# A change to a kernel

A Trainium2 kernel in raw Bass. Each change is traced through the code before it is run; then its result is given, and at the end why.

## The inputs

From the reference program:

~~~python
D_MODEL = 2048
BATCH = 1
SEQ = 256
DEPTH = 2
N_A_LAYERS = DEPTH // 2
N_B_LAYERS = DEPTH - N_A_LAYERS
RMS_EPS = 1e-6
E_A = D_MODEL
POOL_WINDOWS = (2, 4, 8, 16)
N_POOL_GROUPS = len(POOL_WINDOWS)
POOL_GROUP_DIM = E_A // N_POOL_GROUPS
HEAD_DIM = 128
HEADS_PER_GROUP = D_MODEL // HEAD_DIM
DILATED_PAIRS = ((128, 1), (512, 4), (2048, 16))
N_DIL_GROUPS = len(DILATED_PAIRS)
E_B = HEADS_PER_GROUP * HEAD_DIM
ROPE_THETA = 10000.0
NEG_INF = -1e30
N_A_LAYERS_2 = DEPTH // 2
N_B_LAYERS_2 = DEPTH - N_A_LAYERS_2
GM_WIDTH = 2 * D_MODEL
GM_GROUPS = 16
GM_GROUP_DIM = GM_WIDTH // GM_GROUPS
CHUNK = 128
N_HEADS = 16
QK_NOPE_DIM = 128
QK_ROPE_DIM = 64
V_HEAD_DIM = 128
Q_LORA_RANK = 512
KV_LORA_RANK = 512
ATTN_WIDTH = N_HEADS * V_HEAD_DIM
Q_BLOCK = 128
EPS = 1e-6
_drawn_inputs = setup_inputs
def setup_inputs(seed=0):
    out = dict(first_inputs(seed))
    for name, value in second_inputs(seed + 1).items():
        if name != "x":
            out[name + "_2"] = value
    return out
def setup_inputs(seed=0):
    import zlib
    import numpy as np
    out = dict(_drawn_inputs(seed))
    spreads = {}
    factors = {'norm_kv': 3.822,
     'norm_b': 3.725,
     'ada_b_2': 3.884,
     'norm_g_2': 8.0,
     'a_ln_g_2': 8.0,
     'a_ln_b_2': 8.0,
     'a_b_s_2': 3.958,
     'kv_ada_b_2': 8.0,
     'kv_norm_g_2': 8.0,
     'kv_g_kva_2': 23.758,
     'kv_g_kn_2': 24.285,
     'kv_g_kr_2': 27.996,
     'b_g_qa_2': 8.0,
     'b_g_qn_2': 26.569,
     'b_g_qr_2': 30.241}
    for name, (base, spread) in spreads.items():
        noise = np.random.default_rng([zlib.crc32(name.encode()), seed]).standard_normal(out[name].shape)
        drawn = base * np.exp(spread * noise) if base else spread * noise
        out[name] = __import__('jax').numpy.asarray(drawn.astype(out[name].dtype))
    for name, factor in factors.items():
        out[name] = (out[name] * factor).astype(out[name].dtype)
    return out
~~~

## The kernel

This version passes the check below. Parts that the changes do not touch are left out, as marked.

~~~python
from contextlib import ExitStack
import concourse.bass as bass
from concourse import mybir
ALU = mybir.AluOpType
ACT = mybir.ActivationFunctionType
AX_X = mybir.AxisListType.X
F32 = mybir.dt.float32
F32R = mybir.dt.float32r
P = 128
D = 2048
S = 256
NT = S // P
NB = 512
KC = D // P
CPU = 4
EPS = 1e-6
NEG = -1e30
# ... lines 18 to 24 left out
PRODUCTS = [
    ("in_a", 8, NB, 4), ("grp", 4, NB, 1), ("out_a", 4, NB, 4), ("kv", 8, NB, 4),
    ("in_b", 16, NB, 4), ("out_b", 4, NB, 4), ("in_v", 8, NB, 4), ("in_uz", 16, NB, 4),
# ... lines 28 to 34 stand in the diff
    at, out = 0, {}
    for name, n in table:
        out[name] = at
        at += n
    return out
BLOCK0 = starts([(name, n) for name, n, _, _ in PRODUCTS])
UNIT0 = starts([(name, n * u) for name, n, _, u in PRODUCTS])
# ... lines 42 to 49 stand in the diff
    if UNIT0["uq"] <= n < UNIT0["z_uq"] or (UNIT0["z_uq"] <= n < UNIT0["out_q"] and (n - UNIT0["z_uq"]) % 6 in (2, 5)):
        return 2 * QW
# ... lines 52 to 58 stand in the diff
              9: [("weigh", 2)], 10: [("turn", 3)], 11: [("weigh", 3)]}
def uses_of(head_steps):
    k, out = 0, {}
# ... lines 62 to 84 left out
ADA0 = {"in_a": 0, "out_a": 4, "kv": 6, "in_b": 10, "out_b": 14, "in_v": 16, "in_uz": 20, "out_g": 28}
# ... lines 86 to 98 left out
NTAB = 769
class Chain:
    def __init__(self, eng, sem):
        self.eng, self.sem, self.base, self.n = eng, sem, 0, 0
# ... lines 103 to 107 left out
class Loop:
# ... lines 109 to 118 left out
    def __exit__(self, *exc):
        if self.chain is not None and exc[0] is None:
            assert self.chain.n == self.steps, f"the loop makes {self.chain.n} steps, not {self.steps}"
            self.chain.base, self.chain.n = 0, self.before + self.times * self.steps
        return self.ctx.__exit__(*exc)
def peeled(eng, times, body, chain=None, steps=0):
# ... lines 125 to 131 stand in the diff
        def sem(name):
            return ctx.enter_context(nc.semaphore(name))
        res = sb("res", [P, NT, D])
        side = sb("side", [P, NT, D])
        side_flat = side[:].rearrange("p t n -> p (t n)")
        xa = [sb("xa_hi", [P, KC, S], F32R), sb("xa_lo", [P, KC, S], F32R)]
        xb = [sb("xb_hi", [P, KC, S], F32R), sb("xb_lo", [P, KC, S], F32R)]
        raw = [sb(f"raw{i}", [P, CPU * NB]) for i in range(2)]
        w_hi = [sb(f"w_hi{i}", [P, CPU * NB], F32R) for i in range(2)]
        w_lo = [sb(f"w_lo{i}", [P, CPU * NB], F32R) for i in range(2)]
        ada_raw = [sb(f"ada_raw{i}", [P, 2 * NB]) for i in range(2)]
        wide = sb("wide", [P, 2 * NT * D])
        keys = wide[:, 0:16 * S].rearrange("p (h s) -> p h s", h=16)
        keys_flat = wide[:, 0:16 * S]
# ... lines 146 to 151 stand in the diff
        rot = ubuf_flat[:, 768:1024]
        small = sb("small", [P, 768])
        soft0, probs_t, tmp = small[:, 0:384], small[:, 384:768], small[:, 0:NB]
# ... lines 155 to 158 left out
        tab = sb("tab", [P, NTAB])
# ... lines 160 to 165 left out
        silu_row = sb("silu_row", [P, D])
# ... lines 167 to 187 left out
        def at_(a, start, n):
            return a[:, start:start + n] if isinstance(start, int) else a[:, bass.ds(start, n)]
        def v(name, c=0, n=1):
# ... lines 191 to 198 stand in the diff
        gain_ready, root_row = sem("gain_ready"), sem("root_row")
        weighted, squared = sem("weighted"), sem("squared")
        gated = sem("gated")
# ... lines 202 to 205 left out
        hi_done, lo_done, half_used = sem("hi_done"), sem("lo_done"), sem("half_used")
# ... lines 207 to 219 left out
        c_in, c_ready, roped = sem("c_in"), sem("c_ready"), sem("roped")
# ... lines 221 to 232 left out
        spilled, reloaded = sem("spilled"), sem("reloaded")
        held = nc.dram_tensor("held", [S, D], F32, kind="Internal").ap().rearrange("(t p) n -> p t n", p=P)
        gate_rows = nc.dram_tensor("gate_rows", [2, D], F32, kind="Internal").ap()
# ... lines 236 to 247 stand in the diff
                    sp.wait_ge(lo_done, 2 * (n0 - 2) + 2 + 2 * step * j)
                sp.dma_start(raw[n0 % 2][:], src).then_inc(raw_in[n0 % 2], 16)
            def load_ada(m0, step=0, j=0):
                if m0 >= 2:
                    sp.wait_ge(ada_steps, m0 - 1 + step * j)
# ... lines 253 to 286 stand in the diff
                    load_unit(UNIT0["out_a"] + 4 + i, 2, j)
                    load_ada(m0 + i, 2, j)
            n0, m0 = UNIT0["in_b"] + 4, 8 * ADA0["in_b"] + 2
            for j, table in enumerate(ADA_STEPS):
                for q in range(SET_UNITS if j < 4 else GATE_UNITS):
                    load_unit(n0)
# ... lines 293 to 300 left out
            n0, m0 = n0 + 14, m0 + 14
# ... lines 302 to 308 left out
            n0, m0 = UNIT0["out_g"] + 4, 8 * ADA0["out_g"] + 2
            sp.dma_start(mask[:, 0:640], rope_2).then_inc(mask_in, 16)
# ... lines 311 to 318 left out
            while n0 < UNIT0["in_q"]:
                sp.wait_ge(lo_done, 2 * (n0 - 2) + 2)
                dst, src = (a.rearrange("p (i n) -> p i n", i=2)[:, :, 0:CPU // 2 * width(n0)] for a in (raw[n0 % 2][:], units[n0]))
                sp.dma_start(dst, src).then_inc(raw_in[n0 % 2], 16)
# ... lines 323 to 327 left out
            for j in range(3):
                sp.wait_ge(res_ready, 8 + j + 1)
                sp.dma_start(out.rearrange("(t p) n -> p t n", p=P)[:, :, j * NB:(j + 1) * NB],
                             res[:, :, j * NB:(j + 1) * NB]).then_inc(stored, 16)
            for t in range(NT):
                sp.wait_ge(res_ready if t else last_added, 8 + 4 if t else 2)
                sp.dma_start(out[t * P:(t + 1) * P, 3 * NB:], res[:, t, 3 * NB:]).then_inc(stored, 16)
# ... lines 335 to 341 stand in the diff
            pool.wait_ge(squared, 2 * 4)
            pool.dma_start(rows[:], norm_row.to_broadcast([P, D])).then_inc(row_in, 16)
            with Loop(pool, 8) as j:
                pool.wait_ge(turned, TURN0["yg"])
                pool.wait_ge(ws_ready, 1 + j)
                pool.dma_start(ws_raw, spatial[bass.ds(j, 1)].rearrange("u p n -> (u p) n")).then_inc(ws_in, 16)
                pool.wait_ge(row_read, 4 + j)
                pool.dma_start(rows[:, 0:2 * NB], ln_rows[bass.ds(j, 1)].to_broadcast([P, 2 * NB])).then_inc(row_in, 16)
# ... lines 350 to 356 left out
            for i, g in enumerate((g_kr, g_qr)):
                pool.dma_start(g_rot[:, i, :], g.to_broadcast([P, RD])).then_inc(g_in, 16)
            load_gates(1, SMALL0["gate1"], res_ready, 8)
        @block.tensor
        def _(pe):
# ... lines 362 to 370 stand in the diff
                        qs=None, n0=None, then=None, b0=None, split=None, before=None, mid=None, by_tile=False, first=0, by_chunk=False, ahead_at=0,
                        ends=None, between=None, by_half=False, read=None, first_at=0):
                b0 = BLOCK0[name] + b if b0 is None else b0
                qs = range(units_of) if qs is None else qs
                ends = (0, CPU * units_of - 1) if ends is None else ends
                n0 = UNIT0[name] + b * units_of if n0 is None else UNIT0[name] + n0
                ps = [banks[2 * (b0 % 2) + t] for t in range(NT)]
                if qs[0] == 0:
                    pe.wait_ge(bank_free[b0 % 2], 2 * (b0 // 2) + 2 + bs * j)
                for n, q in enumerate(qs, n0):
                    slot = n % 2
# ... lines 382 to 387 stand in the diff
                        order.sort(key=lambda ct: (ct[0] // 2, ct[1]))
                    for cc, t in order:
                        c = CPU * q + cc
                        half, at = cc // 2, cc // 2 * HALF + cc % 2 * cols
                        if by_chunk and c < 2:
                            if t == 0:
# ... lines 394 to 399 stand in the diff
                        if read is not None and c == ends[0]:
                            pe.wait_ge(read, t + 1)
                        if first and c == first_at and t == 0:
                            pe.wait_ge(chunk_lo, first)
                        elif first_group is not None and (c % 2 == 0 or first and c == first_at + 1) and t == 0:
                            g = first_group + c // 2
                            if split is None:
                                pe.wait_ge(turn_free[g % 2], g // 2 + 2)
                            else:
# ... lines 409 to 414 stand in the diff
                            last.then_inc(half_used, 1)
                        elif by_tile and t == 0 and cc == CPU - 1:
                            last.then_inc(tile_done, 1)
                            if between is not None:
                                between()
                        if mid is not None and t == NT - 1:
# ... lines 421 to 425 left out
            def turn(g0, pieces, gs=0, j=0, wait=True):
                bank = turn_bank[g0 % 2]
                if wait:
                    await_turn_bank(g0, gs, j)
                for at, src in pieces:
                    n = src.shape[-1]
                    last = pe.transpose(bank[0:n, at:at + P], src, ident)
                last.then_inc(turned, 1)
            def tiles(src, at, chunks=2, width=P):
                return [(cc * S + t * P, src[:, t, at + cc * width:at + (cc + 1) * width])
                        for cc in range(chunks) for t in range(NT)]
# ... lines 437 to 439 left out
            def turn_gates(name):
                at = MOD0[name]
                pe.wait_ge(mod_ready, (at + KC) // 4)
                pe.transpose(use(SMALL0[name])[0:KC, 0:P], mod[:, at:at + KC], ident).then_inc(small_done, 1)
            def turn_probs(bank, ready, heads, tile1):
                pe.wait_ge(ready, heads)
                for i, src in enumerate((soft0[:, 0:P], tile1[:, 0:P], tile1[:, P:2 * P])):
                    last = pe.transpose(bank[:, i * P:(i + 1) * P], src, ident)
                last.then_inc(small_done, 1)
            def weigh(bank, k_probs, more, at):
                pe.wait_ge(small_free[k_probs % 2], k_probs // 2 + 2 + more)
                vals = [values[:, t, bass.ds(at, P)] for t in range(NT)]
                pe.matmul(bank[:, 0:P], probs_t[:, 0:P], vals[0], start=True, stop=True)
# ... lines 453 to 465 stand in the diff
                    pe.wait_ge(tab_in, 16)
                pe.wait_ge(bank_free[BLOCK0["in_a"] % 2], 4 + 2 * j)
# ... lines 468 to 485 left out
                        turn(TURN0["ya"] + 2 * (j - 1) + i, tiles(rbuf if j % 2 else ubuf, 2 * P * i))
# ... lines 487 to 491 left out
                        turn(TURN0["ya"] + 6 + i, tiles(ubuf, 2 * P * i))
# ... lines 493 to 495 left out
                turn(TURN0["xb"] + g, tiles(res, 2 * P * g))
# ... lines 497 to 500 left out
            for b in range(4):
                product("out_a", b, xa, first_group=None if b else TURN0["ya"],
                        then=turn_last_gated if b == 0 else lambda q: turn_residual(2 * b - 2 + q) if q < 2 else None)
            def kv(j, first):
                product("kv", 0, xb, bs=2, us=8, j=j, first_group=TURN0["xb"] if first else None,
                        then=turn_last_residual if first else None)
# ... lines 507 to 561 left out
            product("out_b", 0, xb, before=await_heads, then=lambda q: turn_heads(3) if q == 1 else None)
# ... lines 563 to 565 left out
                turn(TURN0["xg"] + g, tiles(res, 2 * P * g))
            for b in range(1, 4):
                product("out_b", b, xb, qs=range(3) if b == 3 else None,
                        then=lambda q: turn_sum(2 * b - 2 + q) if q < 2 else None)
            product("out_b", 3, xb, qs=(3,), n0=15, by_tile=True)
            def turn_by_tile(g0, src, at, ready, values):
                for i in range(2):
                    await_turn_bank(g0 + i)
                for t in range(NT):
                    pe.wait_ge(ready, values[t])
                    for i in range(2):
                        for cc in range(2):
                            cols = src[:, t, at + (2 * i + cc) * P:at + (2 * i + cc + 1) * P]
# ... lines 579 to 581 left out
            def turn_last(t):
                b0, g0 = BLOCK0["out_b"] + 3, TURN0["xg"] + 6
                pe.wait_ge(bank_free[b0 % 2], read_out(b0) - 1 + t)
                for i in range(2):
                    if t == 0:
                        await_turn_bank(g0 + i)
                    for cc in range(2):
                        cols = res[:, t, 3 * NB + (2 * i + cc) * P:3 * NB + (2 * i + cc + 1) * P]
# ... lines 590 to 624 left out
                        turn(TURN0["yg"] + i, tiles(yrows, 2 * P * i), 2, before)
# ... lines 626 to 654 left out
            for b in range(2):
                product("dkv", b, xb, cols=288, first_group=None if b else TURN0["xq"],
                        ahead=None if b else (TURN0["xq"], side), ahead_at=1, split=lambda g: 8 + g + 1, first=0 if b else 2)
# ... lines 658 to 692 left out
            def turn_queries(g, ready, j):
# ... lines 694 to 696 left out
                turn(g + 1, tiles(rbuf, 2 * P, 1), 6, j, wait=False)
# ... lines 698 to 734 left out
            def z_uq(j, before):
                for h in range(2):
                    product("z_uq", None, xa, b0=Z_BLOCK0 + 2, bs=2, us=6, j=j, qs=(2 * h, 2 * h + 1), n0=3 * h,
                            mid=first_queries if before is None else None,
                            then=lambda q: latent_step(3 * h + q, j, before))
# ... lines 740 to 751 left out
            product("out_q", 1, xb, b0=OUT_BLOCKS[1], qs=range(3), n0=3, mid=last_output,
                    then=lambda q: latent_step(3 + q, 3, 2) if q < 2 else None)
# ... lines 754 to 756 left out
            for b in range(2):
                product("out_q", b, xb, b0=OUT_BLOCKS[b], qs=(3,), n0=6 + b, before=await_outputs)
# ... lines 759 to 762 left out
        def _(act):
            steps = Chain(act, act_steps)
            def hi_half(n0, i, us=0, j=0):
                if i == 0:
                    act.wait_ge(raw_in[n0 % 2], 16 * (n0 // 2 + 1) + 8 * us * j)
                if n0 >= 2:
                    act.wait_ge(half_used, 2 * (n0 - 2) + i + 1 + 2 * us * j)
                act.activation(half_of(w_hi, n0, i), half_of(raw, n0, i), ACT.Copy).then_inc(hi_done, 1)
            def split_hi(n0, us=0, j=0):
                if n0 >= UNITS:
                    return
                for i in range(2):
                    hi_half(n0, i, us, j)
            def after(name, b, bs=0, us=0, j=0, units_of=4, skip=0):
                n0 = UNIT0[name] + b * units_of
                for q in range(skip, units_of):
                    split_hi(n0 + 2 + q, us, j)
                act.wait_ge(half_used, 2 * (n0 + units_of) + 2 * us * j)
                b0 = BLOCK0[name] + b
                return b0 % 2, [banks[2 * (b0 % 2) + t] for t in range(NT)]
# ... lines 783 to 786 left out
            def hi_of(g0, dst, scale=None, bias=None, gs=0, j=0):
                act.wait_ge(turned, g0 + 1 + gs * j)
                for cc in range(2):
                    src = turn_bank[g0 % 2][:, cc * S:(cc + 1) * S]
                    if bias is not None:
                        last = act.activation(dst(cc), src, ACT.Identity, bias=bias(cc), scale=scale(cc))
                    elif scale is not None:
                        last = act.activation(dst(cc), src, ACT.Copy, scale=scale(cc))
                    else:
                        last = act.activation(dst(cc), src, ACT.Copy)
                last.then_inc(hi_turned, 1)
# ... lines 798 to 836 left out
            def copy_probs(k0, ks=0, j=0):
                act.wait_ge(small_done, k0 + 1 + ks * j)
                act.activation(probs_t, small_bank[k0 % 2][:, 0:384], ACT.Copy).then_inc(small_free[k0 % 2], 1)
            def chunk(X, c):
                return X[0][:, c, :] if isinstance(c, int) else X[0][:, bass.ds(c, 1), :].rearrange("p c s -> p (c s)")
            def first_hi(i):
                act.wait_ge(first_in[i], 16)
                at = slice(i * NB, (i + 1) * NB)
                act.activation(w_hi[0][:, at], raw[0][:, at], ACT.Copy).then_inc(hi_done if i else first_hi_done, 1)
            def split_turned(unit, groups):
                for g in range(8):
                    groups(g)
                    if g == 5:
                        split_hi(unit + 2)
                    elif g == 7:
                        split_hi(unit + 3)
            act.dma_start(raw[0][:, 0:NB], units[0][:, 0:NB]).then_inc(first_in[0], 16)
            act.dma_start(vec[:, 0:KC], vectors[:, 0:KC]).then_inc(gain_in, 16)
# ... lines 855 to 883 stand in the diff
                    act.wait_ge(turned, TURN0["pool"] + 2 * j)
                else:
# ... lines 886 to 892 stand in the diff
                for i in range(2):
                    hi_of(TURN0["pool"] + i, lambda cc: chunk(xb, 4 * j + 2 * i + cc), gs=2, j=j)
            peeled(act, 4, in_a, steps)
            for j in range(4):
                only_split("grp", j, units_of=1)
# ... lines 898 to 901 left out
            def raw_group(g):
# ... lines 903 to 906 left out
                act.activation(side_flat[:, 2 * g * S:2 * (g + 1) * S], bank[:], ACT.Copy).then_inc(hi_turned, 1)
# ... lines 908 to 933 left out
            act.dma_start(held, res[:]).then_inc(spilled, 16)
            def kv(j, first):
                only_split("kv", 0, 8, j, skip=2 * first)
                par, ps = after("kv", 1, us=8, j=j)
                act.wait_ge(inv_ready, 2)
                for t in range(NT):
                    act.activation(at_(values[:, t, :], NB * j, NB), ps[t][:], ACT.Copy, scale=stat[:, 4 + t:5 + t])\
                        .then_inc(bank_free[par], 1)
# ... lines 942 to 955 left out
            def take_gate(b):
# ... lines 957 to 959 left out
                par = (GATE_BLOCK0 + b) % 2
                for t in range(NT):
                    act.activation(rbuf[:, t, :], banks[2 * par + t][:], ACT.Silu, scale=stat[:, 4 + t:5 + t])                        .then_inc(bank_free[par], 1)
# ... lines 963 to 999 left out
            def scaled_group(g):
                act.wait_ge(turned, TURN0["xg"] + g + 1)
# ... lines 1002 to 1006 left out
                last.then_inc(turn_free[(TURN0["xg"] + g) % 2], 1)
            for q in range(16):
                if q == 0:
                    act.wait_ge(gated, 4)
                    act.dma_start(res[:], held).then_inc(reloaded, 16)
# ... lines 1012 to 1052 left out
            for p, g in enumerate(GROUP_ORDER):
# ... lines 1054 to 1068 left out
                elif p == 2:
# ... lines 1070 to 1073 left out
                    act.activation(shift_sums[0], shift_sum, ACT.Copy).then_inc(shift_hi, 1)
# ... lines 1075 to 1096 left out
            def in_v(j, first):
                for b in range(2):
# ... lines 1099 to 1102 left out
                    par, ps = after("in_v", b, us=8, j=j, skip=4 * first * (b == 0))
# ... lines 1104 to 1119 left out
            def in_uz(j, before):
                par, ps = after("in_uz", 0, us=8, j=j)
# ... lines 1122 to 1128 left out
                par, ps = after("in_uz", 1, us=8, j=j)
# ... lines 1130 to 1169 left out
            for g in range(8):
# ... lines 1171 to 1173 left out
                act.activation(turned_rows(g), turn_bank[at % 2][:], ACT.Copy).then_inc(turn_free[at % 2], 1)
# ... lines 1175 to 1180 left out
            for q in range(4):
                split_hi(n0 + q)
                late_modulated(q)
                if q == 1:
                    act.wait_ge(half_used, 2 * n0)
                    par, ps = BLOCK0["dkv"] % 2, [banks[2 * (BLOCK0["dkv"] % 2) + t] for t in range(NT)]
                    for t in range(NT):
                        act.activation(ubuf[:, t, 0:288], ps[t][:, 0:288], ACT.Copy).then_inc(bank_free[par], 1)
# ... lines 1189 to 1193 left out
            par = (BLOCK0["dkv"] + 1) % 2
            ps = [banks[2 * par + t] for t in range(NT)]
            for t in range(NT):
                steps.did(act.activation(ubuf[:, t, 288:NB], ps[t][:, 0:224], ACT.Copy))
                act.activation(small[:, t * RD:(t + 1) * RD], ps[t][:, 224:288], ACT.Copy).then_inc(bank_free[par], 1)
# ... lines 1199 to 1207 left out
            par, ps = after("in_q", 0, skip=2)
            act.wait_ge(rows_split, 8 + 8)
            for t in range(NT):
                steps.did(act.activation(rbuf[:, t, :], ps[t][:], ACT.Copy))
                act.activation(junk[t], ps[t][:], ACT.Square, accum_out=stat[:, 18 + t:19 + t]).then_inc(bank_free[par], 1)
            act.wait_ge(bank_free[par], 2 * (BLOCK0["in_q"] // 2) + 4)
# ... lines 1214 to 1232 left out
            def ukv(b, j):
                par, ps = after("ukv", b, us=2, j=j, units_of=1)
                for t in range(NT):
# ... lines 1236 to 1241 left out
                    act.activation(rbuf[:, t, b * S:(b + 1) * S].rearrange("p (h n) -> p h n", h=2),
                                   src[:, :, 0, :], ACT.Copy).then_inc(bank_free[par], 1)
                b0 = BLOCK0["ukv"] + b
                act.wait_ge(bank_free[par], 2 * (b0 // 2) + 4 + 2 * j)
# ... lines 1246 to 1265 left out
            def queries(b0, n, freed, bs=0, us=0, gs=0, j=0):
                act.wait_ge(half_used, 2 * (n + 1) + 2 * us * j)
                act.wait_ge(turned, freed + gs * j)
                par = b0 % 2
                for t in range(NT):
# ... lines 1271 to 1273 left out
                    act.activation(rbuf[:, t, 2 * P:2 * P + 2 * RD].rearrange("p (h n) -> p h n", h=2),
                                   src[:, :, P:QW], ACT.Copy).then_inc(bank_free[par], 1)
                act.wait_ge(bank_free[par], read_out(b0) + bs * j)
# ... lines 1277 to 1339 left out
        def _(dve):
            steps = Chain(dve, dve_steps)
            def lo_half(n0, i, us=0, j=0):
                dve.wait_ge(hi_done, 2 * n0 + i + 1 + 2 * us * j)
                dve.tensor_tensor(half_of(w_lo, n0, i), half_of(raw, n0, i), half_of(w_hi, n0, i), ALU.subtract)\
                    .then_inc(lo_done, 1)
            def split_lo(n0, us=0, j=0):
                if n0 >= UNITS:
                    return
                for i in range(2):
                    lo_half(n0, i, us, j)
# ... lines 1351 to 1357 stand in the diff
                dve.tensor_tensor_reduce(out=ada_raw[m0 % 2][:], in0=ada_raw[m0 % 2][:],
                                         in1=silu_row[:, m0 % 2 * 2 * NB:(m0 % 2 + 1) * 2 * NB], scale=1.0,
                                         scalar=ada_acc[:, c:c + 1] if m0 % 2 else 0.0, op0=ALU.mult, op1=ALU.add,
                                         accum_out=ada_acc[:, c:c + 1]).then_inc(ada_steps, 1)
            def splits(name, b, us=0, j=0, units_of=4, ada=None, ms=8, then=None, skip=0):
                n0 = UNIT0[name] + b * units_of
                for q in range(skip, units_of):
                    split_lo(n0 + 2 + q, us, j)
                    if ada is not None:
                        add_ada(ada + q, ms, j)
                    if then is not None and q in then:
                        then[q]()
            def after(name, b, us=0, j=0, units_of=4, ada=None, ms=8, then=None, skip=0):
                splits(name, b, us, j, units_of, ada, ms, then, skip)
                n0 = UNIT0[name] + b * units_of
                dve.wait_ge(half_used, 2 * (n0 + units_of) + 2 * us * j)
                b0 = BLOCK0[name] + b
                return b0 % 2, [banks[2 * (b0 % 2) + t] for t in range(NT)]
            def take_ada(a0, as_=1, j=0):
                dve.wait_ge(ada_steps, 8 * a0 + 8 + 8 * as_ * j)
                dve.tensor_tensor(mod[:, bass.ds(4 * a0 + 4 * as_ * j, 4)], ada_acc[:],
                                  vec[:, bass.ds(VEC0["ada_b"] + 4 * a0 + 4 * as_ * j, 4)], ALU.add)\
                    .then_inc(mod_ready, 1)
            def chunk(X, i, c):
                return X[i][:, c, :] if isinstance(c, int) else X[i][:, bass.ds(c, 1), :].rearrange("p c s -> p (c s)")
            def lo_of(g0, X, c0, hi_count, scale=None, shift=None, free=True, gs=0, hs=0, j=0):
                dve.wait_ge(hi_turned, hi_count + hs * j)
                if shift is not None:
                    for cc in range(2):
                        steps.did(dve.tensor_scalar(tmp[:, cc * S:(cc + 1) * S], chunk(X, 0, c0 + cc), -1.0, shift(cc),
                                                    ALU.mult, ALU.add))
                    steps.wait()
                for cc in range(2):
                    src, hi, lo = turn_bank[g0 % 2][:, cc * S:(cc + 1) * S], chunk(X, 0, c0 + cc), chunk(X, 1, c0 + cc)
                    if shift is not None:
                        ins = dve.scalar_tensor_tensor(out=lo, in0=src, scalar=scale(cc), in1=tmp[:, cc * S:(cc + 1) * S],
                                                       op0=ALU.mult, op1=ALU.add)
                    elif scale is not None:
                        ins = dve.scalar_tensor_tensor(out=lo, in0=src, scalar=scale(cc), in1=hi,
                                                       op0=ALU.mult, op1=ALU.subtract)
                    else:
                        ins = dve.tensor_tensor(lo, src, hi, ALU.subtract)
                    if cc == 1 and free:
                        ins.then_inc(turn_free[g0 % 2], 1)
                    elif shift is not None:
                        steps.did(ins)
                if shift is not None:
                    if free:
                        dve.wait_ge(turn_free[g0 % 2], g0 // 2 + 2 + gs // 2 * j)
                    steps.wait()
# ... lines 1408 to 1423 left out
            def more_rows(b):
                at = slice(b * NB, (b + 1) * NB)
                for t in range(NT):
                    dve.tensor_scalar(side[:, t, at], res[:, t, at], stat[:, 4 + t:5 + t], None, ALU.mult).then_inc(rows_begun, 1)
            def rope(ps, b0, bs=0, j=0, pieces=tuple((t, at) for t in range(NT) for at in (0, S))):
                free = bank_free[b0 % 2]
                h2 = HD // 2
                for t, at in pieces:
# ... lines 1432 to 1439 left out
                    if at:
                        ins.then_inc(free, 1)
                        dve.wait_ge(free, read_out(b0) - 1 + t + bs * j)
# ... lines 1443 to 1451 left out
            def add_gated(b0, gates, blocks, at):
# ... lines 1453 to 1459 left out
                for t in range(NT):
                    cols = at_(res[:, t, :], at, NB)
                    last = dve.tensor_tensor(cols, cols, rbuf[:, t, :], ALU.add)
                last.then_inc(res_ready, 1)
            def add_last_out():
                n0, m0, b0 = UNIT0["out_g"] + 28, 8 * ADA0["out_g"] + 28, BLOCK0["out_g"] + 7
# ... lines 1466 to 1487 left out
            def first_lo(i):
                dve.wait_ge(hi_done if i else first_hi_done, 1)
                at = slice(i * NB, (i + 1) * NB)
                dve.tensor_tensor(w_lo[0][:, at], raw[0][:, at], w_hi[0][:, at], ALU.subtract)\
                    .then_inc(lo_done if i else first_lo_done, 1)
            def split_turned(stage, groups, unit=0):
                for g in range(8):
                    groups(g)
# ... lines 1496 to 1533 stand in the diff
                for t in range(NT):
                    dve.tensor_tensor(y[:, t, :], ps[t][:], side[:, t, j * NB:(j + 1) * NB], ALU.mult)\
                        .then_inc(bank_free[par], 1)
                if j:
                    for g in (2 * j - 2, 2 * j - 1):
                        lo_of(TURN0["ya"] + g, xa, 2 * g, HI0["ya"] + g + 1, lambda cc: v("scale_a", 2 * g + cc))
            def lo_residual(g):
                lo_of(TURN0["xb"] + g, xb, 2 * g, HI0["xb"] + g + 1, lambda cc: v("norm_kv", 2 * g + cc))
            def add_block_a(b):
                b0 = BLOCK0["out_a"] + b
                dve.wait_ge(half_used, 2 * (UNIT0["out_a"] + 4 * b + 4))
# ... lines 1545 to 1548 left out
            n0, m0 = UNIT0["out_a"] + 2, 8 * ADA0["out_a"]
# ... lines 1550 to 1577 left out
            def kv(j, first):
                par, ps = after("kv", 0, us=8, j=j, ada=8 * ADA0["kv"], skip=2 * first)
                dve.wait_ge(turned, TURN0["k"] + 2 * j)
                rope(ps, BLOCK0["kv"], 2, j, ((0, 0), (0, S)))
                splits("kv", 1, 8, j, ada=8 * ADA0["kv"] + 4,
                       then={0: lambda: rope(ps, BLOCK0["kv"], 2, j, ((1, 0), (1, S))),
                             3: lambda: take_ada(ADA0["kv"], j=j)})
                for i in range(2):
                    dve.wait_ge(hi_turned, HI0["xb"] + 8 + i + 1 + 2 * j)
# ... lines 1587 to 1596 left out
            def mask_scores(k):
                ps = [small_bank[(k + i) % 2] for i in range(3)]
# ... lines 1599 to 1682 left out
            m0 = 8 * ADA0["in_b"]
# ... lines 1684 to 1725 left out
            n0, m0 = UNIT0["out_b"], 8 * ADA0["out_b"]
# ... lines 1727 to 1818 left out
            def in_v(j, first):
                for b in range(2):
                    par, ps = after("in_v", b, us=8, j=j, ada=8 * ADA0["in_v"] + 4 * b, skip=2 * first * (b == 0),
                                    then={3: lambda: take_ada(ADA0["in_v"], j=j)} if b else None)
# ... lines 1823 to 1853 left out
            def in_uz(j, before, last_half):
# ... lines 1855 to 1877 left out
                splits("in_uz", 1, 8, j, ada=8 * ADA0["in_uz"] + 4,
                       then={3: lambda: take_ada(ADA0["in_uz"], j=j)})
# ... lines 1880 to 2078 left out
def constants():
# ... lines 2080 to 2082 left out
    tab = np.zeros((P, NTAB), f32)
# ... lines 2084 to 2099 left out
    masks = np.concatenate([np.where(b, 0, NEG) for b in blocks], 1).astype(f32)
    causal = np.where(k <= q, 0, NEG)
    second = np.concatenate([causal, 0 * causal, causal, *rotary(RD)], 1).astype(f32)
    pools = []
# ... lines 2104 to 2108 left out
def kernel(**inputs):
# ... lines 2110 to 2113 left out
    def units(w, cols, chunks):
# ... lines 2115 to 2129 left out
    parts = [
# ... lines 2131 to 2147 left out
    ada = [w.reshape(2, D // 2, -1, P).transpose(2, 0, 3, 1).reshape(-1, P, D // 2)
           for w in (a["ada_w_2"][0], a["kv_ada_w_2"], a["ada_w_2"][1])]
    columns = [a[n] for n in ("norm_a", "scale_a", "norm_kv", "norm_b", "norm_f")]
    columns += [a["norm_g_2"][0], a["norm_g_2"][1], a["kv_norm_g_2"], a["a_b_s_2"],
                a["kv_g_kva_2"], a["b_g_qa_2"], a["kv_g_kn_2"], a["b_g_qn_2"],
                a["ada_b_2"][0], a["kv_ada_b_2"], a["ada_b_2"][1]]
    vectors = np.concatenate([c.reshape(-1, P) for c in columns]).T
# ... lines 2155 to 2161 stand in the diff
        "g_kr": a["kv_g_kr_2"].reshape(1, RD), "g_qr": a["b_g_qr_2"].reshape(1, RD),
    }
    arrays = {k: np.ascontiguousarray(v) for k, v in arrays.items()}
    assert arrays["units"].shape[0] == UNITS and arrays["ada_units"].shape[0] == ADA_UNITS
# ... lines 2166 to 2171 left out
~~~

## The check

Each version is built for the chip and then run in the instruction-level simulator with its race detector on. The run must end, and the outputs must be finite and agree with the reference within bounds. A version can fail by a data race, a semaphore race, a deadlock, NaN or inf, wrong values, a read of memory that it has not written, or a refusal by the build. The simulator fills memory that was never written with NaN and refuses most reads of bytes that still belong to an earlier tile. The race detector takes semaphore waits and drains, with what follows from them, as order. Queue order serves between TensorE's matmuls and transposes, except in the row-tile case below; on another engine it does not order a compute instruction's write after an earlier compute instruction's read, whatever the distance. It also counts as data races, when nothing orders them, two engines on one PSUM bank and 32-partition quadrant, reads included; two matmuls from different row tiles of one tiling mode into one bank and quadrant; and two Pool instructions in which different Q7 cores both read or both write the same 16 partitions, the cores being counted from each operand's start partition. A wait on an engine's compute instruction covers its earlier compute instructions. Most reads of SBUF or PSUM bytes last written under another tensor's name are refused, padding included.

## Change 1, to the kernel above

~~~diff
--- before.py
+++ after.py
@@ -28,7 +28,7 @@
     ("out_g", 8, NB, 4), ("dkv", 2, 288, 4), ("in_q", 2, NB, 4), ("ukv", 8, NB, 1),
     ("uq", 2, 2 * QW, 1), ("z_uq", 18, None, 1), ("out_q", 4, NB, 4),
 ]
-TURNS = [("xa", 8), ("pool", 8), ("ya", 8), ("xb", 8), ("k", 8), ("q", 32), ("xg", 8),
+TURNS = [("pool", 8), ("ya", 8), ("xb", 8), ("k", 8), ("q", 32), ("xg", 8),
          ("yg", 16), ("xq", 8), ("ckv", 2), ("kr", 1), ("cq", 2), ("kn", 8), ("uq", 24)]
 SMALLS = [("in_b", 80), ("xg", 1), ("gate0", 1), ("in_uz", 16), ("gate1", 1), ("uq", 48)]
 def starts(table):
@@ -42,8 +42,8 @@
 UNITS = sum(n * u for _, n, _, u in PRODUCTS)
 TURN0, SMALL0 = starts(TURNS), starts(SMALLS)
 HALF = CPU // 2 * NB
-X_PIECES = ((0, 256), (256, 512), (512, 1024), (1024, 1536), (1536, 2048))
-X_PIECE_OF = (0, 1, 2, 2, 3, 3, 4, 4)
+X_PIECES = ((0, 1), (1, 2), (2, 4), (4, 8), (8, 12), (12, 16))
+X_PIECE_OF = [i for i, (a, b) in enumerate(X_PIECES) for _ in range(a, b)]
 def width(n):
     if UNIT0["dkv"] <= n < UNIT0["in_q"]:
         return 288
@@ -52,7 +52,7 @@
     return NB
 def half_of(a, n, i):
     return a[n % 2][:, i * HALF:i * HALF + CPU // 2 * width(n)]
-HI0 = starts([("xa", 8), ("pool", 8), ("ya", 8), ("xb", 16), ("o", 8), ("xg", 8), ("yg", 16),
+HI0 = starts([("pool", 8), ("ya", 8), ("xb", 16), ("o", 8), ("xg", 8), ("yg", 16),
               ("ckv", 2), ("cq", 2), ("o2", 8)])
 HEAD_STEPS = {2: [("scores", 0)], 4: [("turn", 0), ("scores", 1)], 5: [("weigh", 0)],
               6: [("turn", 1), ("scores", 2)], 7: [("weigh", 1)], 8: [("turn", 2), ("scores", 3)],
@@ -125,7 +125,7 @@
     body(0, True)
     with Loop(eng, times - 1, chain, steps) as j:
         body(j + 1, False)
-def build(nc, x, units, ada_units, vectors, tables, masks, pools, rope_2, spatial, norm_row, c_row, ln_rows, g_kr, g_qr, out):
+def build(nc, x, x_turned, units, ada_units, vectors, tables, masks, pools, rope_2, spatial, norm_row, c_row, ln_rows, g_kr, g_qr, out):
     with ExitStack() as ctx:
         def sb(name, shape, dt=F32):
             return ctx.enter_context(nc.sbuf_tensor(name, shape, dt))
@@ -146,6 +146,7 @@
         values = wide[:, 16 * S:].rearrange("p (t n) -> p t n", t=NT)
         vmix = wide[:].rearrange("p (t n) -> p t n", t=NT)
         pool_tab = wide[:, 0:4 * 384]
+        xt = wide[:, KC * S:].rearrange("p (c s) -> p c s", c=KC)
         ubuf = sb("ubuf", [P, NT, NB])
         ubuf_flat = ubuf[:].rearrange("p t n -> p (t n)")
         rbuf = sb("rbuf", [P, NT, NB])
@@ -191,8 +192,9 @@
             return vec[:, VEC0[name] + c:VEC0[name] + c + n]
         banks = [ctx.enter_context(nc.psum_tensor(f"bank{i}", [P, NB], F32)) for i in range(8)]
         turn_bank, small_bank = banks[4:6], banks[6:8]
-        x_in, first_in = [sem(f"x_in{i}") for i in range(len(X_PIECES))], [sem(f"first_in{i}") for i in range(2)]
-        ident_in, gain_in, first_hi_done, first_lo_done = sem("ident_in"), sem("gain_in"), sem("first_hi_done"), sem("first_lo_done")
+        x_in, x_hi, x_split = [sem(f"x_in{t}") for t in range(NT)], sem("x_hi"), sem("x_split")
+        xt_in, first_in = [sem(f"xt_in{i}") for i in range(len(X_PIECES))], [sem(f"first_in{i}") for i in range(2)]
+        gain_in, first_hi_done, first_lo_done = sem("gain_in"), sem("first_hi_done"), sem("first_lo_done")
         tab_in, vec_in, mask_in, pool_in = (sem(n) for n in ("tab_in", "vec_in", "mask_in", "pool_in"))
         ws_in, g_in, stored = sem("ws_in"), sem("g_in"), sem("stored")
         row_in, row_read = sem("row_in"), sem("row_read")
@@ -236,12 +238,12 @@
         block = ctx.enter_context(nc.Block())
         @block.sync
         def _(sp):
-            def load_x(i):
+            def load_xt(i):
                 a, b = X_PIECES[i]
-                sp.dma_start(res[:, :, a:b], x.rearrange("(t p) n -> p t n", p=P)[:, :, a:b]).then_inc(x_in[i], 16)
-            load_x(0)
-            sp.dma_start(tab[:, 0:P], tables[:, 0:P]).then_inc(ident_in, 16)
-            load_x(1)
+                sp.dma_start(xt[:, a:b, :], x_turned[:, a:b, :]).then_inc(xt_in[i], 16)
+            load_xt(0)
+            load_xt(1)
+            load_xt(2)
             def load_unit(n0, step=0, j=0):
                 src = units[n0] if isinstance(j, int) else units[bass.ds(n0 + step * j, 1)].rearrange("u p n -> (u p) n")
                 if n0 >= 2:
@@ -253,34 +255,34 @@
                 src = ada_units[m0] if isinstance(j, int) else ada_units[bass.ds(m0 + step * j, 1)].rearrange("u p n -> (u p) n")
                 sp.dma_start(ada_raw[m0 % 2][:], src).then_inc(ada_in[m0 % 2], 16)
             sp.dma_start(raw[0][:, HALF:], units[0][:, HALF:]).then_inc(raw_in[0], 16)
-            load_x(2)
             load_unit(1)
-            load_x(3)
+            load_xt(3)
+            load_xt(4)
+            load_xt(5)
+            load_unit(2)
             sp.dma_start(vec[:, KC:], vectors[:, KC:]).then_inc(vec_in, 16)
-            load_x(4)
-            sp.dma_start(tab[:, P:], tables[:, P:]).then_inc(tab_in, 16)
-            for n in range(2, 6):
-                load_unit(n)
+            load_unit(3)
+            sp.dma_start(tab[:], tables).then_inc(tab_in, 16)
+            load_unit(4)
+            for t in range(NT):
+                load_unit(5 + t)
+                sp.dma_start(res[:, t, :], x[t * P:(t + 1) * P, :]).then_inc(x_in[t], 16)
+            load_unit(7)
+            sp.dma_start(pool_tab, pools).then_inc(pool_in, 16)
+            load_unit(8)
             for m in range(2):
                 load_ada(m)
-            sp.dma_start(pool_tab, pools).then_inc(pool_in, 16)
-            load_unit(6)
-            load_ada(2)
-            load_unit(7)
-            for m in range(3, 5):
+            load_unit(9)
+            for m in range(2, 4):
                 load_ada(m)
-            load_unit(8)
-            for m in range(5, 7):
-                load_ada(m)
-            load_unit(9)
-            load_ada(7)
             with Loop(sp, UNIT0["grp"] // 2 - 3) as j:
                 for i in range(2):
                     load_unit(10 + i, 2, j)
-                    load_ada(8 + i, 2, j)
+                    load_ada(4 + i, 2, j)
             n0, m0 = UNIT0["grp"] + 4, 8 * ADA0["out_a"] + 2
             for n in range(4):
                 load_unit(n0 + n)
+                load_ada(m0 - 4 + n)
             sp.dma_start(mask[:], masks).then_inc(mask_in, 16)
             with Loop(sp, (UNIT0["in_b"] - UNIT0["out_a"]) // 2) as j:
                 for i in range(2):
@@ -335,7 +337,7 @@
             sp.wait_ge(stored, 5 * 16)
         @block.gpsimd
         def _(pool):
-            pool.wait_ge(lo_done, 4)
+            pool.wait_ge(lo_done, 2 * 7 + 1)
             pool.dma_start(silu_row[:], c_row.to_broadcast([P, D])).then_inc(c_in, 16)
             pool.wait_ge(roped, 1)
             pool.dma_start(rows[:], norm_row.to_broadcast([P, D])).then_inc(row_in, 16)
@@ -362,9 +364,7 @@
             def turn_ahead(g0, src, i, groups=8):
                 g = i + 2
                 if g < 8:
-                    if src is res:
-                        pe.wait_ge(x_in[X_PIECE_OF[g]], 16)
-                    elif g % 2 == 0:
+                    if g % 2 == 0:
                         pe.wait_ge(rows_begun, 2 + g)
                     turn(g0 + g, tiles(src, 2 * P * g))
             def product(name, b, X, units_of=4, cols=NB, bs=0, us=0, j=0, first_group=None, chunk0=0, ahead=None,
@@ -382,6 +382,11 @@
                     if before is not None:
                         before(q)
                     order = [(cc, t) for cc in range(CPU) for t in range(NT)]
+                    if by_chunk and q == 0:
+                        pe.wait_ge(x_hi, 1)
+                        pe.wait_ge(first_hi_done, 1)
+                        for t in range(NT):
+                            pe.matmul(ps[t][:, 0:cols], X[0][:, 0, t * P:(t + 1) * P], w_hi[0][:, 0:cols], start=True, stop=False)
                     if by_tile:
                         order.sort(key=lambda ct: ct[1])
                     elif by_half:
@@ -394,6 +399,8 @@
                                 pe.wait_ge(lo_done if c else first_lo_done, 1)
                         elif cc % 2 == 0 and t == 0:
                             pe.wait_ge(lo_done, 2 * n + half + 1 + 2 * us * j)
+                        if by_chunk and t == 0:
+                            pe.wait_ge(x_split, c + 1)
                         hi, lo = (w[slot][:, at:at + cols] for w in (w_hi, w_lo))
                         if ahead is not None and c % 2 == ahead_at and t == 0:
                             turn_ahead(*ahead, c // 2)
@@ -409,6 +416,8 @@
                                 pe.wait_ge(rows_split, split(c // 2))
                         xh, xl = (X[i][:, chunk0 + c, t * P:(t + 1) * P] for i in range(2))
                         for k, (l, r) in enumerate(((xh, hi), (xh, lo), (xl, hi))):
+                            if by_chunk and c == k == 0:
+                                continue
                             last = pe.matmul(ps[t][:, 0:cols], l, r, start=c == ends[0] and k == 0,
                                              stop=c == ends[1] and k == 2)
                         if t == NT - 1 and cc % 2:
@@ -453,13 +462,8 @@
                 pe.matmul(bank[:, P:2 * P], probs_t[:, P:2 * P], vals[0], start=True, stop=False)
                 pe.matmul(bank[:, P:2 * P], probs_t[:, 2 * P:3 * P], vals[1], start=False, stop=True)\
                     .then_inc(small_done, 1)
-            pe.wait_ge(ident_in, 16)
-            for g in range(2):
-                pe.wait_ge(x_in[X_PIECE_OF[g]], 16)
-                turn(TURN0["xa"] + g, tiles(res, 2 * P * g))
             def in_a(j, first):
-                product("in_a", 0, xa, bs=2, us=8, j=j, first_group=TURN0["xa"] if first else None,
-                        ahead=(TURN0["xa"], res) if first else None, by_chunk=first, ahead_at=1)
+                product("in_a", 0, xa, bs=2, us=8, j=j, by_chunk=first)
                 product("in_a", 1, xa, bs=2, us=8, j=j)
                 if first:
                     pe.wait_ge(pool_in, 16)
@@ -855,29 +859,33 @@
             act.dma_start(raw[0][:, NB:HALF], units[0][:, NB:HALF]).then_inc(first_in[1], 16)
             act.wait_ge(bank_free[0], 1)
             act.activation(stat[:, 87:88], stat[:, 72:73], ACT.Copy)
-            for g in range(8):
-                if g < 2:
-                    first_hi(g)
-                elif g == 2:
+            def turned_hi(c):
+                act.wait_ge(xt_in[X_PIECE_OF[c]], 16)
+                act.activation(xa[0][:, c, :], xt[:, c, :], ACT.Copy, scale=v("norm_a", c)).then_inc(x_hi, 1)
+            act.wait_ge(gain_in, 16)
+            for c in range(KC):
+                if c:
+                    turned_hi(c)
+                if c < 2:
+                    first_hi(c)
+                elif c == 3:
                     act.wait_ge(raw_in[0], 16)
                     hi_half(0, 1)
                     hi_half(1, 0)
-                else:
-                    hi_half(g // 2, g % 2)
-                if g == 0:
-                    act.wait_ge(gain_in, 16)
-                hi_of(TURN0["xa"] + g, lambda cc: chunk(xa, 2 * g + cc), lambda cc: v("norm_a", 2 * g + cc))
-            split_hi(UNIT0["in_a"] + 4)
+                elif c % 2:
+                    hi_half((c + 1) // 4, (c + 1) // 2 % 2)
+            hi_half(UNIT0["in_a"] + 4, 1)
             act.wait_ge(vec_in, 16)
-            act.wait_ge(c_in, 16)
-            act.activation(silu_row[:], silu_row[:], ACT.Silu).then_inc(c_ready, 1)
             split_hi(UNIT0["in_a"] + 5)
             for t in range(NT):
+                act.wait_ge(x_in[t], 16)
                 steps.did(act.activation(side[:, t, :], res[:, t, :], ACT.Square, accum_out=stat[:, t:t + 1]))
+                if t == 0:
+                    split_hi(UNIT0["in_a"] + 6)
+                    split_hi(UNIT0["in_a"] + 7)
             act.wait_ge(tab_in, 16)
             steps.wait()
             act.activation(stat[:, 2:4], stat[:, 0:2], ACT.Sqrt, scale=1.0 / D, bias=eps).then_inc(rms_ready, 1)
-            split_hi(UNIT0["in_a"] + 6)
             def in_a(j, first):
                 par, ps = after("in_a", 0, us=8, j=j, skip=4 * first)
                 if not first:
@@ -886,7 +894,12 @@
                     act.wait_ge(inv_ready, 1)
                 for t in range(NT):
                     act.activation(ubuf[:, t, :], ps[t][:], ACT.Copy, scale=stat[:, 4 + t:5 + t]).then_inc(bank_free[par], 1)
-                par, ps = after("in_a", 1, us=8, j=j, skip=first)
+                if first:
+                    split_hi(UNIT0["in_a"] + 8)
+                    act.wait_ge(c_in, 16)
+                    act.activation(silu_row[:], silu_row[:], ACT.Silu).then_inc(c_ready, 1)
+                    split_hi(UNIT0["in_a"] + 9)
+                par, ps = after("in_a", 1, us=8, j=j, skip=4 * first)
                 for t in range(NT):
                     act.activation(at_(side[:, t, :], NB * j, NB), ps[t][:], ACT.Silu, scale=stat[:, 4 + t:5 + t])\
                         .then_inc(bank_free[par], 1)
@@ -1351,7 +1364,7 @@
             def add_ada(m0, ms=0, j=0):
                 dve.wait_ge(ada_in[m0 % 2], 16 * (m0 // 2 + 1) + 8 * ms * j)
                 c = m0 % 8 // 2
-                if m0 % 2:
+                if m0 % 2 or m0 < 0:
                     dve.wait_ge(ada_steps, m0 + ms * j)
                 elif m0 >= 8 or not isinstance(j, int):
                     dve.wait_ge(mod_ready, m0 // 8 + ms // 8 * j)
@@ -1496,38 +1509,46 @@
                     if g in (5, 7):
                         q = (g - 5) // 2
                         split_lo(UNIT0[stage] + unit + 2 + q)
-            for g in range(8):
-                if g < 2:
-                    first_lo(g)
-                elif g == 2:
+            def turned_lo(c):
+                dve.wait_ge(x_hi, c + 1)
+                dve.scalar_tensor_tensor(out=xa[1][:, c, :], in0=xt[:, c, :], scalar=v("norm_a", c), in1=xa[0][:, c, :],
+                                         op0=ALU.mult, op1=ALU.subtract).then_inc(x_split, 1)
+            dve.wait_ge(gain_in, 16)
+            dve.wait_ge(xt_in[0], 16)
+            dve.tensor_scalar(xa[0][:, 0, :], xt[:, 0, :], v("norm_a", 0), None, ALU.mult).then_inc(x_hi, 1)
+            for c in range(KC):
+                turned_lo(c)
+                if c < 2:
+                    first_lo(c)
+                elif c == 3:
                     lo_half(0, 1)
                     lo_half(1, 0)
-                else:
-                    lo_half(g // 2, g % 2)
-                if g == 0:
-                    dve.wait_ge(gain_in, 16)
-                lo_of(TURN0["xa"] + g, xa, 2 * g, HI0["xa"] + g + 1, lambda cc: v("norm_a", 2 * g + cc))
-            split_lo(UNIT0["in_a"] + 4)
+                elif c % 2:
+                    lo_half((c + 1) // 4, (c + 1) // 2 % 2)
+            lo_half(UNIT0["in_a"] + 4, 1)
             dve.wait_ge(vec_in, 16)
-            dve.wait_ge(c_ready, 1)
-            add_ada(0)
             split_lo(UNIT0["in_a"] + 5)
-            add_ada(1)
             split_lo(UNIT0["in_a"] + 6)
-            add_ada(2)
+            split_lo(UNIT0["in_a"] + 7)
             dve.wait_ge(rms_ready, 1)
             dve.reciprocal(stat[:, 4:6], stat[:, 2:4]).then_inc(inv_ready, 1)
-            for m in range(3, 5):
-                add_ada(m)
             def in_a(j, first):
-                for b in range(2):
-                    splits("in_a", b, 8, j, ada=8 * ADA0["in_a"] + 4 * b, skip=first * (1 if b else 4),
-                           then={3: lambda: take_ada(ADA0["in_a"], j=j)} if b else None)
+                if first:
+                    for i in range(2):
+                        split_lo(UNIT0["in_a"] + 8 + i)
+                        if i == 0:
+                            dve.wait_ge(c_ready, 1)
+                        for m in range(2):
+                            add_ada(2 * i + m)
+                for b in range(0 if not first else 2, 2):
+                    splits("in_a", b, 8, j, ada=8 * ADA0["in_a"] + 4 * b - 4,
+                           then=None if b else {3: lambda: take_ada(ADA0["in_a"], j=j - 1)})
                 for i in range(2):
                     lo_of(TURN0["pool"] + i, xb, 4 * j + 2 * i, HI0["pool"] + i + 1, gs=2, hs=2, j=j)
             peeled(dve, 4, in_a, steps)
             for j in range(4):
-                par, ps = after("grp", j, units_of=1)
+                par, ps = after("grp", j, units_of=1, ada=8 * ADA0["out_a"] - 4 + j,
+                                then={0: lambda: take_ada(ADA0["out_a"] - 1)} if j == 3 else None)
                 if j >= 2:
                     dve.wait_ge(turned, TURN0["ya"] + 2 * (j - 1))
                 y = ubuf if j % 2 else rbuf
@@ -2155,7 +2176,7 @@
     spatial = a["a_w_s_2"][0].transpose(0, 2, 1).reshape(8, 2, P, P).transpose(0, 2, 1, 3).reshape(8, P, 2 * P)
     tab, masks, second, pools = constants()
     arrays = {
-        "x": a["x"][0], "units": np.concatenate(parts), "ada_units": np.concatenate(ada), "vectors": vectors,
+        "x": a["x"][0], "x_turned": a["x"][0].T.reshape(KC, P, S).transpose(1, 0, 2), "units": np.concatenate(parts), "ada_units": np.concatenate(ada), "vectors": vectors,
         "tables": tab, "masks": masks, "pools": pools, "rope_2": second, "spatial": spatial,
         "norm_row": a["norm_f"].reshape(1, D), "c_row": a["c_2"].reshape(1, D),
         "ln_rows": np.concatenate([a["a_ln_g_2"].reshape(8, NB), a["a_ln_b_2"].reshape(8, NB)], 1),
~~~

### Trace

1. Hunks in order.
- TURNS and HI0 lose "xa". X_PIECES now count chunks: 1, 1, 2, 4, 4, 4.
- `xt` views `wide[:, 4096:8192]`. `x_in` has two semaphores; `xt_in` (six), `x_hi` and `x_split` are new; `ident_in` is gone.
- SP loads xt pieces, units, tables, x rows, pools and ada units in a new order. Its loop loads ada from 4, and the tail adds ada 30 to 33.
- Pool waits for `lo_done` 15 before loading `silu_row`.
- PE drops the xa turns, adds an early matmul on chunk 0, and waits on `x_hi` and `x_split`.
- Act writes xa[0] chunks 1 to 15. DVE writes xa[0] chunk 0 and all of xa[1].
- The ada sums move four later, with a negative m0. The host adds `x_turned`.

2. Space and shape. `wide` has 2*2*2048 = 8192 columns, so `xt` is 4096 columns, or 16 chunks of 256. `pool_tab` takes 0 to 1535 and is disjoint. `x_turned` is [128, 16, 256], and its slices match `xt[:, a:b, :]`. The name stays `wide`, so no read crosses tensor names. Later, `values` is overwritten in kv, after PE has consumed x_split 16 and many products.

3. Counts of unit halves. Act makes (0, second half) and (1,0) at c=3, (1,1) at c=5, (2,0) at 7, (2,1) at 9, (3,0) at 11, (3,1) at 13 and (4,0) at 15. After the loop come (4,1), then units 5, 6, 7, 8 and 9. DVE follows the same sequence, so `hi_done` and `lo_done` stay at 2n+i+1. The second trip begins at 2+8 = 10. No unit is skipped or doubled.

4. Can the first block lock up? (2,0) at c=7 needs half_used 1, which is chunks 0 and 1. (4,0) at c=15 needs 5, which is chunks 8 and 9 of unit 2. Those need x_split 10 and the lo of (2,0), both earlier. Unit 6 is loaded after lo_done 10, and x row 0 is issued before it, so Act's `x_in[0]` wait precedes no circular need. Unit 7 needs lo_done 12, and unit 5 is split before that. x row 1 is issued after load_unit(6), which needs lo_done 10. The chain advances.

5. Ada sequence. Loads 0 and 1 come before unit 9; 2 and 3 need ada_steps 1 and 2. The first trip adds 0 to 3 after `c_ready`. Act does the Silu between units 8 and 9, with `c_in` released at lo_done 15. In trip j=1, m0=-4 gives ada_in[0] >= 16*(-1)+64 = 48, the third load on slot 0, which is unit 4. `m0 < 0` gives ada_steps >= 4. Column c = (-4)%8//2 = 2 is right. Then take_ada(0, j-1) waits for 8. Block b=1 adds 8 to 11 with mod_ready >= 1. At j=3 the last is 27, and grp adds 28 to 31 and takes group 3 at ada_steps 32. The SP loop has 32//2-3 = 13 trips, loading ada 4 to 29; the tail begins at 34-4 = 30. Counts agree.

6. PE's early matmul. It writes each of the two banks with start=True using xh and hi of chunk 0, and `c == k == 0` skips the repeated product. The lo products follow with start=False. The sum is complete, and the banks were awaited through `bank_free`. Columns 0 to 511 of w_hi[0] come from first_hi(0), covered by `first_hi_done`. The values would be right if xa[0] chunk 0 is ready.

7. Who proves that chunk 0 is ready? PE waits with `pe.wait_ge(x_hi, 1)`. DVE writes it by `dve.tensor_scalar(xa[0][:, 0, :], ...).then_inc(x_hi, 1)`. Act also increments the same semaphore: `act.activation(xa[0][:, c, :], ...).then_inc(x_hi, 1)` for c=1 onward. Does anything make Act's first increment follow DVE's?
Act's path is `gain_in` 16, first_hi(0) on `first_in[0]`, then `xt_in[1]` 16, then the activation. DVE's path is `gain_in` 16, `xt_in[0]` 16, then the tensor_scalar. On this path Act does not wait on `x_hi`, `x_split` or anything else from DVE; its earlier `bank_free[0]` wait concerns an older event. Its first half_used wait is at c=7.
Could the DMAs order them? `xt_in[0]` and `xt_in[1]` belong to separate DMAs. The Trainium skill, in "DMA: Bandwidth & Descriptors", says completion is not FIFO per issuing engine. Even with both landed, Act and DVE are independent queues.

8. Consequence with numbers. If Act finishes chunk 1 first, x_hi is 1 with chunk 0 unwritten. PE passes and reads xa[0] chunk 0. DVE's own turned_lo(0) wait on x_hi >= 1 can likewise be met by Act's increment, although the bytes it needs come from its preceding instruction. The Vector engine page of the Trainium skill says such a same-engine read needs a semaphore. Two unordered increments can therefore meet one wait, on any run's ordering graph. For c=1, DVE's wait for 2 can also be met by Act's chunks 1 and 2 without DVE's increment.

9. Remaining places. `x_split` is incremented by DVE only and waited on by PE at c+1, so it has one source. `hi_done`, `lo_done` and `first_hi_done` keep one source each. Removing eight xa turns shifts g by an even number, so bank parity and the `g//2+2` waits remain consistent. Identity use is covered by the printed `pe.wait_ge(tab_in, 16)` before the pool turns. The operands of the new instructions are all SBUF at partition 0 and F32 or F32R, with per-partition scalars from `vec`, covered by `gain_in`. No build fault appears.

10. Weighing. Only `x_hi` is unsound. Its two writers, DVE for chunk 0 and Act from chunk 1, have no order, yet waits for 1 tell them apart. In the likely timing DVE increments first and the data is right, so wrong values are only possible, while the ambiguous semaphore is present on every schedule. The forecast is a semaphore race on `x_hi`, at the first waits for 1.

Verdict before the run: it fails with a semaphore race (chance of passing: 8 in 100).

### Result

The version failed with a semaphore race.

~~~text
SemaphoreRace: DVE (I-12337) waits for semaphore $102 x_hi >= 1, which can be met by DVE (I-12335) (incremented it to 1) and also by Activation (I-9357) (incremented it to 2): on hardware the wait may pass after either.
~~~

## Trying a fix

Steps 7 and 8 found it: DVE I-12337 is the wait in `turned_lo(0)`, I-12335 DVE's chunk 0, Activation I-9357 a rival increment. Here each of the two counts gets one source: chunk 0 moves to DVE's `x_split`. PE's `x_hi` wait and later `turned_lo` waits share the slip.

~~~diff
--- before.py
+++ after.py
@@ -384,5 +384,5 @@
                     order = [(cc, t) for cc in range(CPU) for t in range(NT)]
                     if by_chunk and q == 0:
-                        pe.wait_ge(x_hi, 1)
+                        pe.wait_ge(x_split, 1)
                         pe.wait_ge(first_hi_done, 1)
                         for t in range(NT):
@@ -401,5 +401,5 @@
                             pe.wait_ge(lo_done, 2 * n + half + 1 + 2 * us * j)
                         if by_chunk and t == 0:
-                            pe.wait_ge(x_split, c + 1)
+                            pe.wait_ge(x_split, c + 2)
                         hi, lo = (w[slot][:, at:at + cols] for w in (w_hi, w_lo))
                         if ahead is not None and c % 2 == ahead_at and t == 0:
@@ -1511,10 +1511,10 @@
                         split_lo(UNIT0[stage] + unit + 2 + q)
             def turned_lo(c):
-                dve.wait_ge(x_hi, c + 1)
+                dve.wait_ge(x_hi if c else x_split, max(c, 1))
                 dve.scalar_tensor_tensor(out=xa[1][:, c, :], in0=xt[:, c, :], scalar=v("norm_a", c), in1=xa[0][:, c, :],
                                          op0=ALU.mult, op1=ALU.subtract).then_inc(x_split, 1)
             dve.wait_ge(gain_in, 16)
             dve.wait_ge(xt_in[0], 16)
-            dve.tensor_scalar(xa[0][:, 0, :], xt[:, 0, :], v("norm_a", 0), None, ALU.mult).then_inc(x_hi, 1)
+            dve.tensor_scalar(xa[0][:, 0, :], xt[:, 0, :], v("norm_a", 0), None, ALU.mult).then_inc(x_split, 1)
             for c in range(KC):
                 turned_lo(c)
~~~

`x_hi` now counts only Act's chunks 1 to 15, so chunk c is ready at c. `x_split` counts only DVE: 1 for chunk 0's high part, then c + 2 for each low part, ending at 17. No semaphore is added. The risk is a miscounted wait, or a second fault in the moved ada sums or the left-out lines that the first message hid; the printed counts agree, so a pass is likely. Chance of passing: 85 in 100.

The patched version passed the check.

The run confirms that `x_hi` with Activation as its one source and `x_split` with DVE as its one source pass the check; the patched version was not run on a chip. The patch cures the fault and gives up no part of the change: the early matmul stays. The four edits ran together, so none is proven alone. A new semaphore for chunk 0 should serve too. One source for each count is more than the rule asks: two sources may share a count where the order named below holds. Among the later `turned_lo` waits the slip reaches chunks 1 to 6; from chunk 8 on Activation's increments follow its `half_used` wait at c=7, which follows DVE's chunk 0.

## Why change 1 failed

For a wait for at least a count, an increment that it did not count is safe when it is ordered after the wait or after the counted increments; Activation's chunk 1 was ordered after neither. A chip could be harmed (not run): PE could read chunk 0 before it is written, and DVE could subtract stale columns. Before the change Activation alone wrote the high parts, through `hi_of` and `hi_turned`.

The trace in hindsight. The forecast was right, by the real cause. Step 7 decided it: it listed both engines' waits and found none linking Activation's first increment to DVE's. Step 8 applied that to the very DVE wait for 1 in the message. Recounted: the ada wait is 16*(-1)+64 = 48; the SP loop has 13 trips and its tail loads 30 to 33. Step 9's "all SBUF" is false for the early matmul, whose output is a PSUM bank; that did not bear on the result. Step 10's clause that waits for 1 tell the two writers apart is wrong as written: they cannot. Step 10's timing, DVE first, was a guess, and the message's values 1 and then 2 bear it out for this run. The patched version passes with the ada and unit code unchanged, and with the early matmul unchanged but for its wait on `x_split`, which settles those doubts for the simulator.

To carry over. When two engines increment one counting semaphore, check for each wait that every increment it does not count is ordered after the wait or after the increments that it counts; otherwise the count may not say which chunk is ready.
